# A change to a kernel

A Trainium2 kernel in raw Bass. Each change is traced through the code before it is run; then its result is given, and at the end why.

## The inputs

From the reference program:

~~~python
D_MODEL = 1024
BATCH = 1
SEQ = 512
DEPTH = 2
A_HEADS = 4
A_HEAD_DIM = 128
IDX_HEADS = 8
IDX_DIM = 64
TOPK_MAX = 256
Q_BLOCK = 128
B_HEADS = 4
B_HEAD_DIM = 128
CONV_WIDTH = 4
GDN_CHUNK = 64
C_HEADS = 4
C_KEY_DIM = 64
C_VAL_DIM = 128
RET_CHUNK = 64
D_FF = 4 * D_MODEL
ROPE_THETA = 10000.0
EPS = 1e-6
N_BRANCH = 3
A_W = A_HEADS * A_HEAD_DIM
B_W = B_HEADS * B_HEAD_DIM
C_W = C_HEADS * C_VAL_DIM
C_QK = C_HEADS * C_KEY_DIM
IN_WIDTHS = (A_W, A_HEAD_DIM, A_HEAD_DIM, IDX_HEADS * IDX_DIM, IDX_DIM, IDX_HEADS,
             B_W, B_W, B_W, B_HEADS, B_HEADS, B_W,
             C_QK, C_QK, C_W, C_W,
             N_BRANCH * D_MODEL)
IN_WIDTH = sum(IN_WIDTHS)
kernel_name = "hybrid_dsa_gdn_retention_gated_merge"
_drawn_inputs = setup_inputs
def setup_inputs(seed: int = 0) -> dict:
    key = jax.random.key(seed)
    ks = jax.random.split(key, 16)
    f32 = jnp.float32
    def gain(k, width):
        return 1.0 + 0.05 * jax.random.normal(k, (DEPTH, width), f32)
    x = jax.random.normal(ks[0], (BATCH, SEQ, D_MODEL), f32)
    ln_mix_pre = gain(ks[1], D_MODEL)
    w_in = jax.random.normal(ks[2], (DEPTH, D_MODEL, IN_WIDTH), f32) * D_MODEL ** -0.5
    gdn_conv = jax.random.normal(ks[3], (DEPTH, CONV_WIDTH, 3 * B_W), f32) * CONV_WIDTH ** -0.5
    gdn_a_log = jnp.log(jax.random.uniform(ks[4], (DEPTH, B_HEADS), f32, 1.0, 16.0))
    dt_init = jnp.exp(jax.random.uniform(ks[5], (DEPTH, B_HEADS), f32, math.log(1e-3), math.log(1e-1)))
    gdn_dt_bias = dt_init + jnp.log(-jnp.expm1(-dt_init))
    gdn_norm = gain(ks[6], B_HEAD_DIM)
    w_branch = jax.random.normal(ks[7], (DEPTH, A_W + B_W + C_W, D_MODEL), f32) * A_W ** -0.5
    w_out = jax.random.normal(ks[8], (DEPTH, D_MODEL, D_MODEL), f32) * D_MODEL ** -0.5
    ln_mix_post = gain(ks[9], D_MODEL)
    ln_mlp_pre = gain(ks[10], D_MODEL)
    w_up = jax.random.normal(ks[11], (DEPTH, D_MODEL, D_FF), f32) * D_MODEL ** -0.5
    w_down = jax.random.normal(ks[12], (DEPTH, D_FF, D_MODEL), f32) * D_FF ** -0.5
    ln_mlp_post = gain(ks[13], D_MODEL)
    return {"x": x, "ln_mix_pre": ln_mix_pre, "w_in": w_in, "gdn_conv": gdn_conv,
            "gdn_a_log": gdn_a_log, "gdn_dt_bias": gdn_dt_bias, "gdn_norm": gdn_norm,
            "w_branch": w_branch, "w_out": w_out, "ln_mix_post": ln_mix_post,
            "ln_mlp_pre": ln_mlp_pre, "w_up": w_up, "w_down": w_down, "ln_mlp_post": ln_mlp_post}
def setup_inputs(seed=0):
    import zlib
    import numpy as np
    out = dict(_drawn_inputs(seed))
    spreads = {}
    factors = {}
    for name, (base, spread) in spreads.items():
        noise = np.random.default_rng([zlib.crc32(name.encode()), seed]).standard_normal(out[name].shape)
        drawn = base * np.exp(spread * noise) if base else spread * noise
        out[name] = __import__('jax').numpy.asarray(drawn.astype(out[name].dtype))
    for name, factor in factors.items():
        out[name] = (out[name] * factor).astype(out[name].dtype)
    return out
~~~

## The kernel

This version passes the check below. Parts that the changes do not touch are left out, as marked.

~~~python
from collections import Counter
from contextlib import ExitStack
import numpy as np
import concourse.bass as bass
from concourse import mybir
F32 = mybir.dt.float32
F32R = mybir.dt.float32r
ALU = mybir.AluOpType
ACT = mybir.ActivationFunctionType
AX = mybir.AxisListType
P = 128
D = 1024
S = 512
DEPTH = 2
KT = D // P
ST = S // P
# ... lines 17 to 54 left out
for _name, _w in (("ident", P), ("ones", P), ("cosA", S), ("sinA", S), ("cosI", S), ("sinI", S), ("cosR", S), ("sinR", S), ("decay", H * S),
# ... lines 56 to 66 left out
def tables():
# ... lines 68 to 84 left out
    put("ident", np.eye(P))
# ... lines 86 to 96 left out
def schedule():
    prefix = [("norm",), ("misc",)]
# ... lines 99 to 302 left out
    before = ("mgate", "A", 3)
# ... lines 304 to 317 left out
        before = ("merge", "A", j)
    fin("B", lambda h: ("act", "oT", ST - 1), ("dve", "z", H - 1))
    later = {n: [] for n in todo}
    for n, (_, after, _) in todo.items():
# ... lines 322 to 352 left out
        t, after, _ = todo[n]
# ... lines 354 to 504 left out
                [("il", s[1], 2 * s[2] + i) for i in range(2)] if k == "index" else \
                [("p1" if k == "left" else "ro" if k == "rv" else k, *(s[1:2] if k == "rv" else s[1:]))]
            for name, b in zip(names, TAKEN[s]):
                use(name, b)
        elif k in ("unit", "va_turn", "misc_turn", "fin", "gcum", "rows"):
            use(s)
        elif k in ("rv", "av") and s[2] == 0:
            use(("ro" if k == "rv" else "ao", s[1]), 3)
    return uses, list(last)
MID, BEFORE_OUT = bank_plan()
RET = {(_h, _m): 2 * (ST * (_h // 2) + _m) + _h % 2 for _h in range(H) for _m in range(ST)}
FIN = {(_b, _h): 4 * _i + _h + 1 for _i, _b in enumerate("CB") for _h in range(H)}
def dense_plan():
    uses, drain = {}, []
    def use(name, signals):
        uses[name] = len(drain)
        drain.extend(signals)
    for s in PE_ORDER:
        k = s[0]
        if k == "conv":
            use(s, [("conv", s[1] + 1)])
        elif k == "misc":
            use(s, [("misc_T", 3)] * 2)
        elif k == "va":
            use(s, [("va_T", 1)])
        elif k == "rot" and s[1] != 4:
            use(s, [("rot_copy", s[1] + 1)])
        elif k == "cv":
            if s[1] == 0:
                use(s, [("cv_in", t + 1) for t in range(ST)])
        elif k in ("cg", "z"):
            use(s, [(k + "_w", s[1] + 1)])
        elif k == "gate":
            use(s, [("gateC", s[2] + 1)])
        elif k == "mergeC":
            use(s, [("gy", 2 * s[1] + 1), ("gy", 2 * s[1] + 2)])
        elif k == "merge":
            n = 8 * "AB".index(s[1]) + 2 * s[2]
            use(s, [("gy", KT + n + 1), ("gy", KT + n + 2)])
        elif k == "mgate":
            use(s, [("gtanh", 8 * "AB".index(s[1]) + s[2] + 1)])
    assert len(drain) % 4 == 0
    use("out1", [("gained", 2 * t + 2) for t in range(ST)])
    return uses, drain
DENSE, DRAIN = dense_plan()
def build(nc, ws, wo, par, post, tab, x_in, out, rows_d, mt_d, x_d, xt_d):
    with ExitStack() as ctx:
        def sb(name, shape, dt=F32, where=ctx):
            return where.enter_context(nc.sbuf_tensor(name, shape, dt))
        sems, seen_by = {}, {e: {} for e in ("act", "dve")}
# ... lines 555 to 561 stand in the diff
            return sems[name]
        def inc(name, n=1, times=1):
            counted[name] += n * times
            return sem(name), n
        def on(name, v, of=None):
            return sem(name), v + (per_layer[name] * (layer if of is None else of) if name in per_layer else before[name])
        kept = {n: ctx.enter_context(nc.semaphore(n)) for n in ("basics_in", "x_saved", "blank_saved", "tables_in", "pars_in")}
        tabs = sb("tabs", [P, NTAB])
        pars = sb("pars", [P, NPAR])
        a_hi = sb("a_hi", [P, KT, S], F32R)
        a_lo = sb("a_lo", [P, KT, S], F32R)
        raw = sb("raw", [P, 2, SLAB])
        w_hi = sb("w_hi", [P, 2, SLAB], F32R)
        w_lo = sb("w_lo", [P, 2, SLAB], F32R)
        wide = sb("wide", [P, ST, D])
        wt = wide[:].rearrange("p t (a s) -> p (t a) s", a=2)
        gt = sb("gt", [P, 4, S])
        small = sb("small", [P, 512])
        sqs = sb("sqs", [P, 2, S])
        post2 = sqs[:].rearrange("p a s -> p (a s)")
        x = sb("x", [P, ST, D])
        xw = x[:].rearrange("p t (a s) -> p (t a) s", a=2)
        with ExitStack() as mix:
            qkv = sb("qkv", [P, CONVS, S], where=mix)
            qa = sb("qa", [P, H, S], where=mix)
            ka = sb("ka", [P, S], where=mix)
            va = sb("va", [P, ST, P], where=mix)
            iq = sb("iq", [P, H, S], where=mix)
            ik = sb("ik", [P, S], where=mix)
            oc = sb("oc", [P, H, S], where=mix)
            bw = sb("bw", [P, 10, S], where=mix)
            with ExitStack() as u:
                cqk = sb("cqk", [P, 4, S], where=u)
                cv = sb("cv", [P, ST, S], where=u)
                rp = sb("rp", [P, 2, S], where=u)
            with ExitStack() as u:
                sc = sb("sc", [P, S], where=u)
                work = sb("work", [P, S], where=u)
                rl = sb("rl", [P, 2, S], where=u)
                negb = sb("negb", [P, S], where=u)
                pr = sb("pr", [P, H, S], where=u)
                pt = sb("pt", [P, 2, S], where=u)
            with ExitStack() as u:
                y_hi = sb("y_hi", [P, H, S], F32R, where=u)
                y_lo = sb("y_lo", [P, H, S], F32R, where=u)
                mt = sb("mt", [P, 3, S], where=u)
        with ExitStack() as o:
            pg = sb("pg", [P, D], where=o)
            s_hi = sb("s_hi", [P, len(STAYING), SLAB], F32R, where=o)
# ... lines 611 to 622 left out
        def T(name, i=0, w=None):
            a, n = TAB[name]
            w = w or n
            return tabs[:, a + i * w:a + (i + 1) * w]
# ... lines 627 to 629 left out
        iw = small[:, 16:48]
        ab, nab, bb_ = small[:, 48:64], small[:, 64:80], small[:, 80:96]
        e1, l1, eb, sp = small[:, 96:112], small[:, 112:128], small[:, 128:144], small[:, 144:160]
        gg, beta, gc = small[:, 160:176], small[:, 176:192], small[:, 192:208]
        ea, bhalf, b1 = small[:, 208:212], small[:, 212:228], small[:, 228:244]
        eglast, gdif, egl, egc, kps = (small[:, 408 + 16 * i:424 + 16 * i] for i in range(5))
        mx8 = small[:, 264:272]
        rmax, nmax, rsum, rinv = (small[:, 272 + 4 * i:276 + 4 * i] for i in range(4))
        bneg = small[:, 288:289]
        ghalf = small[:, 289:290]
        def norm_cols(norm, t):
            at = 296 + 28 * ("post_mix", "pre_mlp", "post_mlp", "pre_mix").index(norm) + 7 * t
            return [small[:, at + i:at + i + 1] for i in range(7)]
        def act_norm(act, sig, own):
            def squares(norm, t, part, src):
                if "any_sq" in sig.seen:
                    own(sig.seen["any_sq"])
                n = src.shape[-1] // S
                sq = gt[:, 0:n, :].rearrange("p a s -> p (a s)")
                sig(act.activation(sq, src, ACT.Square, accum_out=norm_cols(norm, t)[part]), "sq_" + norm)
                sig.seen["any_sq"] = "sq_" + norm
            def root(norm, t, parts):
                cols = norm_cols(norm, t)
                if parts == 2:
                    act.wait_ge(*on("sum_" + norm, t + 1))
                else:
                    own("sq_" + norm)
                v = cols[2 if parts == 2 else 0]
                sig(act.activation(cols[5], v, ACT.Ln, scale=1.0 / D, bias=EPS), "ln")
                own("ln")
                sig(act.activation(cols[4], cols[5], ACT.Exp, scale=-0.5), "r_" + norm)
            return squares, root
        def dve_norm(dve, sig, own):
            def total(norm, t, at):
                cols = norm_cols(norm, t)
                dve.wait_ge(*on("sq_" + norm, at))
                sig(dve.tensor_tensor(cols[2], cols[0], cols[1], ALU.add), "sum_" + norm)
            def rstd(norm, t, parts, of=None):
                cols = norm_cols(norm, t)
                dve.wait_ge(*on("r_" + norm, t + 1, of))
                v = cols[2 if parts == 2 else 0]
                sig(dve.tensor_scalar(cols[3], v, -0.5 / D, -0.5 * EPS, ALU.mult, ALU.add), "rstd")
                own("rstd")
                sig(dve.scalar_tensor_tensor(out=cols[5], in0=cols[4], scalar=cols[3], in1=cols[4],
                                             op0=ALU.mult, op1=ALU.mult), "rstd")
                own("rstd")
                sig(dve.scalar_tensor_tensor(out=cols[6], in0=cols[5], scalar=1.5, in1=cols[4],
                                             op0=ALU.add, op1=ALU.mult), "rstd")
                own("rstd")
                return cols[6]
# ... lines 680 to 687 stand in the diff
            return total, rstd, diagonal, scaled
        def signals(eng, who):
            seen = seen_by[who]
            def sig(ins, name):
                seen[name] = seen.get(name, 0) + 1
                ins.then_inc(*inc(name))
            def own(name):
                eng.wait_ge(sem(name), seen[name])
            sig.seen = seen
            return seen, sig, own
        MT, AT = [bw[:, n, :] for n in range(ST)], [bw[:, ST + n, :] for n in range(ST)]
        eg = [bw[:, 8 + i, :] for i in range(2)]
        B = {"misc": bw[:, 8, :], "va": bw[:, 9, :], "rows": bw[0:2 * ST * H, 8, 0:P], "Kp": bw[:, 8, :], "St": bw[:, 9, :]}
        gcr, br_ = [xw[:, n, :] for n in range(ST)], [xw[:, ST + n, :] for n in range(ST)]
        for i in range(2):
            for j, n in enumerate(("X", "XT")):
                B[n, i] = xw[:, 2 * i + j, :]
            for j, n in enumerate(("CT", "P1")):
                B[n, i] = xw[:, 4 + 2 * j + i, :]
        blk, yb, ytb = xw[:, 4, 0:S // 2], xw[:, 4, S // 2:], xw[:, 5, 0:S // 2]
        ytmp = xw[:, 5, S // 2:S // 2 + BASE * BASE // 4]
        last_of_chunk = xw[:, 0:ST, :].rearrange("p t (h c) -> p t h c", h=H)[:, :, :, P - 1]
        def square(ap):
            return ap.rearrange("p (i j) -> p i j", i=BASE)
        def in_blocks(dram):
            return bass.AP(dram.tensor, 0, [[BPITCH, P], [P, BASE], [1, BASE]])
        def in_rows(dram, n):
            return bass.AP(dram.tensor, n * H * HPITCH, [[P, P], [HPITCH, H], [1, P]])
        def heads(ap):
            return ap.rearrange("p (h c) -> p h c", h=H)
        def over(ap, n):
            return ap.unsqueeze(2).broadcast_to([P, H, n])
        def each(ap):
            return ap.unsqueeze(1).broadcast_to([P, H, P])
        def blocks(ap, l, odd):
            return ap.rearrange("p (m two b) -> p m two b", two=2, b=2 ** l)[:, :, odd, :]
        def packed(ps, l):
            return ps[:, 0:S // 2].rearrange("p (m b) -> p m b", b=2 ** l)
        def cut(n):
            return slice(n * P, (n + 1) * P)
        def rot_dest(r):
            if r < 4:
                return cqk[:, r, :], "R"
            if r == 4:
                return ik[:], "I"
            if r < 9:
                return iq[:, r - 5, :], "I"
            if r == 9:
                return ka[:], "A"
# ... lines 737 to 758 left out
                return [("rows_T", 1)]
            if k == "kk":
                return [("MT", a[0] + 1)]
            if k == "kq":
                return [("AT", a[0] + 1)]
            if k == "kn":
                return [("K", a[0] + 1)]
            if k == "vn":
                return [("vb", a[0] + 1)]
            if k == "p1":
                return [(f"P1{a[0] % 2}", level_count(*a))]
            if k == "xx":
                return [(f"X{a[0] % 2}", (LEVELS - 1 - FIRST) * (a[0] // 2) + a[1] - FIRST + 1)]
            if k == "xt":
                return [(f"XT{a[0] % 2}", level_count(*a))]
            if k == "wT":
                return [("wTn", a[0])]
            if k == "v2":
                return [("vnew", a[0] + 1)]
            if k == "oT":
                return [("ob", a[0] + 1)]
            if k == "st":
                return [("St", a[0] + 1)]
            if k == "il":
                return [("relu", LOGITS[a[0]] + a[1] + 1)]
            if k == "as":
                return [("smax", H * TURN[a[0]] + a[1] + 1)]
            if k == "pt":
                return [("pt", SPREAD[a[0]] + a[1] + 1)]
            if k == "ao":
                return [("oa", TURN[a[0]] + 1)]
            if k == "fin":
                return [("fin_ln", FIN[a])]
            raise ValueError(name)
        def mid(eng, name):
            if name[0] == "hT":
                eng.wait_ge(*on("h_turned", name[1] + 1))
                return (psD + psM)[name[1]]
            if name[0] == "ro":
                eng.wait_ge(*on("ret_pv", RET[name[1], ST - 1] + 1))
            elif name[0] == "ao":
                eng.wait_ge(*on("att_pv", SPREAD[name[1]] + name[1] + 1))
            else:
                eng.wait_ge(*on("small_done", MID[name][1]))
            return psM[MID[name][0]]
        def slab(eng, step, i=0):
            eng.wait_ge(*on("slab_done", SLAB_OF[step, i] + 1))
        def dbank(step, i=0):
            return psD[(DENSE[step] + i) % 4]
        def x1_T(t, k):
# ... lines 809 to 815 stand in the diff
            dve.wait_ge(*on("w_hi", n + 1, l))
            if l or n > 1:
                dve.wait_ge(*on("slab_done", n - 1, l))
            dve.tensor_tensor(w_lo[:, s, :], raw[:, s, :], w_hi[:, s, :].bitcast(F32), ALU.subtract) \
# ... lines 820 to 827 stand in the diff
                    if t == ST - 1:
                        ins.then_inc(*inc("h_turned"))
                if layer and t == ST - 2:
                    ins.then_inc(*inc("slab_done"))
        with nc.Block() as block:
            @block.sync
            def _(sp):
                basics = 2 * P
                sp.dma_start(tabs[:, 0:basics], tab[:, 0:basics]).then_inc(kept["basics_in"], 16)
                for t in range(ST):
                    sp.dma_start(x[:, t, :], x_in[:, t * D:(t + 1) * D]).then_inc(sem(f"x_in{t}"), 16)
                for s in range(2):
                    sp.dma_start(raw[:, s, :], ws[s]).then_inc(sem(f"raw_in{s}"), 16)
                sp.dma_start(pars[:], par[0]).then_inc(kept["pars_in"], 16)
                for t in range(ST):
                    sp.wait_ge(sem(f"x_in{t}"), 16)
                    sp.dma_start(out[:, t * D:(t + 1) * D], x[:, t, :]).then_inc(kept["x_saved"], 16)
                for s in range(2):
                    sp.wait_ge(sem("split"), s + 1)
                    sp.dma_start(raw[:, s, :], ws[2 + s]).then_inc(sem(f"raw_in{s}"), 16)
                sp.dma_start(tabs[:, basics:], tab[:, basics:]).then_inc(kept["tables_in"], 16)
                with sp.Fori(2, DEPTH * NSLAB // 2) as it:
                    for s in range(2):
                        sp.wait_ge(sem("split"), it * 2 + (s - 1))
                        sp.dma_start(raw[:, s, :], ws[bass.ds(it * 2 + s, 1)].rearrange("a p n -> (a p) n")) \
                            .then_inc(sem(f"raw_in{s}"), 16)
            @block.scalar
            def _(act):
                seen, sig, own = signals(act, "act")
                squares, root = act_norm(act, sig, own)
                act.preload_act_table_set("natural_log_exp_and_others")
                for t in range(ST):
                    act.wait_ge(sem(f"x_in{t}"), 16)
                    squares("pre_mix", t, 0, x[:, t, :])
                    root("pre_mix", t, 1)
            @block.vector
            def _(dve):
                seen, sig, own = signals(dve, "dve")
# ... lines 866 to 872 stand in the diff
                def round_(s):
                    pool.tensor_tensor(w_hi[:, s, 0:1], raw[:, s, 0:1], T("ones")[:, 0:1], ALU.mult)
                    pool.tensor_scalar(w_hi[:, s, 1:], raw[:, s, 1:], 1.0, 1.0, ALU.mult, ALU.mult) \
                        .then_inc(sem("w_hi"), 1)
                pool.wait_ge(kept["basics_in"], 16)
                for i in range(4):
                    s = i % 2
                    pool.wait_ge(sem(f"raw_in{s}"), 16 * (i // 2 + 1))
                    if i >= 2:
                        pool.wait_ge(sem("slab_done"), i - 1)
                    round_(s)
                pool.memset(cqk[:], 0.0).then_inc(sem("blank"), 1)
                with pool.Fori(2, DEPTH * NSLAB // 2) as it:
                    for s in range(2):
                        pool.wait_ge(sem("slab_done"), it * 2 + (s - 1))
                        pool.wait_ge(sem(f"raw_in{s}"), it * 16 + 16)
                        round_(s)
            for layer in range(DEPTH):
                @block.tensor
                def _(pe):
                    def passes(out, lhi, llo, rhi, rlo, start, stop):
                        pe.matmul(out, lhi, rhi, start=start, stop=False)
                        pe.matmul(out, lhi, rlo, start=False, stop=False)
                        return pe.matmul(out, llo, rhi, start=False, stop=stop)
                    def tslab(out, s, ka_=KT, off=0, step=P, y=False, n=P, ks=None, cols=slice(0, S)):
                        ins = None
                        hi, lo = (y_hi, y_lo) if y else (a_hi, a_lo)
                        for k in ks or range(ka_):
                            c = slice(k * step + off, k * step + off + n)
                            ins = passes(out, w_hi[:, s, c], w_lo[:, s, c], hi[:, k, cols], lo[:, k, cols],
                                         k == 0, k == ka_ - 1)
                        return ins
                    def nslab(outs, s, k0, ks, n, first, last, hi=a_hi, lo=a_lo, ts=range(ST), w=(w_hi, w_lo)):
                        ins = None
                        for t in ts:
                            for k in range(ks):
                                c = slice(k * (SLAB // ks), k * (SLAB // ks) + n)
                                ins = passes(outs[t], hi[:, k0 + k, cut(t)], lo[:, k0 + k, cut(t)],
                                             w[0][:, s, c], w[1][:, s, c],
                                             first and k == 0, last and k == ks - 1)
                        return ins
                    def slab_in(step, i=0):
                        return ring(SLAB_OF[step, i])
                    def ring(n):
                        pe.wait_ge(*on("split", n + 1))
                        return slot(n)
                    def slot(n):
                        return (layer * NSLAB + n) % 2
                    def bank(u):
# ... lines 922 to 934 left out
                    def by_heads(name, lhs, rhs):
                        ps = small_bank(name)
                        for h in range(H):
                            ins = pe.matmul(ps[:, cut(h)], lhs(h), rhs(h), start=True, stop=True)
                        small_done(ins)
                    def halves(name, lhs, rhs, l, odd):
                        ps = small_bank(name)
                        for h in range(H):
                            ins = pe.matmul(ps[:, h * P // 2:(h + 1) * P // 2], lhs[:, cut(h)],
                                            blocks(rhs[:, cut(h)], l, odd), start=True, stop=True)
                        small_done(ins)
                    def turn_heads(name, src):
                        ps = small_bank(name)
                        for h in range(H):
                            ins = pe.transpose(ps[:, cut(h)], src(h), T("ident"))
# ... lines 950 to 977 left out
                    def misc_turn():
                        pe.wait_ge(*on("misc_T", 1))
                        ps = small_bank(("misc_turn",))
                        for t in range(ST):
                            ins = pe.transpose(ps[:, t * NMISC:(t + 1) * NMISC], B["misc"][IK:IK + NMISC, cut(t)],
                                               T("ident")[IK:IK + NMISC, IK:IK + NMISC])
                        small_done(ins)
                    def gcum():
# ... lines 986 to 988 left out
                        small_done(pe.matmul(ps[:, 0:ST * H], T("tri"), gg, start=True, stop=True))
                    def va_():
                        dense_T(("va",))
                    def va_turn():
                        pe.wait_ge(*on("va_T", 1))
                        turn_heads(("va_turn",), lambda t: B["va"][:, cut(t)])
# ... lines 995 to 997 left out
                    def unit(j):
# ... lines 999 to 1002 left out
                        small_done(pe.matmul(ps[:, :], T("ones"), sqs[:, j % 2, :], start=True, stop=True))
# ... lines 1004 to 1009 left out
                    def rs(a, m):
                        pe.wait_ge(*on("rot_done", 4))
                        banks = [small_bank(("rs", 2 * a + i, m)) for i in range(2)]
                        for i, ps in enumerate(banks):
                            hp = slice(64 * i, 64 * i + 64)
                            small_done(pe.matmul(ps[:, 0:S - m * P], cqk[hp, 2 + a, cut(m)],
                                                 cqk[hp, a, m * P:], start=True, stop=True))
                    def rv(h, m):
# ... lines 1018 to 1021 left out
                        pe.matmul(o[:, m * P:], cv[:, m, cut(h)], rp[:, i % 2, 0:S - m * P],
                                  start=m == 0, stop=m == ST - 1).then_inc(*inc("ret_pv", 1))
                    def kB(h, n):
                        return qkv[:, h, cut(n)]
                    def rows():
                        pe.wait_ge(*on("gc", 1))
                        ps = small_bank(("rows",))
                        small_done(pe.transpose(ps[0:2 * ST * H, 0:P], small[:, 176:208], T("ident")))
                    def vn(n):
                        pe.wait_ge(*on("unit_done", 2 * H))
                        pe.wait_ge(*on("silu", CONVS))
                        turn_heads(("vn", n), lambda h: qkv[:, 2 * H + h, cut(n)])
# ... lines 1034 to 1036 left out
                    def kq(n):
                        by_heads(("kq", n), lambda h: kB(h, n), lambda h: qkv[:, H + h, cut(n)])
                    def kn(n):
                        turn_heads(("kn", n), lambda h: kB(h, n))
                    def left(n, l):
# ... lines 1042 to 1048 left out
                        by_heads(("p1", n, l), lambda h: B["CT", i][:, cut(h)], lambda h: B["X", i][:, cut(h)])
# ... lines 1050 to 1060 left out
                    def xt(n, l):
                        if l == LEVELS - 1:
                            right("xt", n, l)
                        else:
                            for s, v in drained(("xx", n, l)):
                                pe.wait_ge(*on(s, v))
                            turn_heads(("xt", n, l), lambda h: B["X", n % 2][:, cut(h)])
                    def scan_w(n):
                        pe.wait_ge(*on(f"XT{n % 2}", level_count(n, LEVELS - 1)))
                        pe.wait_ge(*on("Kp", n))
                        by_heads(("wT", n), lambda h: B["Kp"][:, cut(h)], lambda h: B["XT", n % 2][:, cut(h)])
                    def scan_v(n):
# ... lines 1073 to 1078 left out
                        for h in range(H):
                            ins = pe.matmul(ps[:, cut(h)], B["XT", n % 2][:, cut(h)], qkv[:, 2 * H + h, cut(n)],
                                            start=True, stop=n == 0)
                            if n:
                                ins = pe.matmul(ps[:, cut(h)], B["P1", n % 2][:, cut(h)], B["St"][:, cut(h)],
                                                start=False, stop=True)
                        small_done(ins)
                    def scan_o(n):
# ... lines 1087 to 1090 left out
                        for h in range(H):
                            ins = pe.matmul(ps[:, cut(h)], MT[n][:, cut(h)], AT[n][:, cut(h)],
                                            start=True, stop=n == 0)
                            if n:
                                ins = pe.matmul(ps[:, cut(h)], B["St"][:, cut(h)], qkv[:, H + h, cut(n)],
                                                start=False, stop=True)
                        small_done(ins)
                    def st(n):
                        pe.wait_ge(*on("vnew", n + 1))
                        pe.wait_ge(*on("Kpp", n + 1))
                        by_heads(("st", n), lambda h: kB(h, n), lambda h: MT[n][:, cut(h)])
                    def index(tb, a):
                        pe.wait_ge(*on("rot_done", 9))
                        banks = [small_bank(("il", tb, 2 * a + i)) for i in range(2)]
                        for i, ps in enumerate(banks):
                            hp = slice(64 * i, 64 * i + 64)
                            small_done(pe.matmul(ps[:, 0:(tb + 1) * P], iq[hp, a, cut(tb)],
                                                 ik[hp, 0:(tb + 1) * P], start=True, stop=True))
                    def as_(tb, h):
                        pe.wait_ge(*on("rot_done", ROTS))
                        ps = small_bank(("as", tb, h))
                        small_done(pe.matmul(ps[:, 0:(tb + 1) * P], qa[:, h, cut(tb)], ka[:, 0:(tb + 1) * P],
                                             start=True, stop=True))
                    def pt_(tb, m):
                        pe.wait_ge(*on("prob", H * (TURN[tb] + 1)))
                        turn_heads(("pt", tb, m), lambda h: pr[:, h, cut(m)])
# ... lines 1117 to 1123 left out
                    def fin(br, h):
                        pe.wait_ge(*on("fin_sq", FIN[br, h]))
                        ps = small_bank(("fin", br, h))
                        small_done(pe.matmul(ps[:, :], T("ones"), fin_parts(br, h)[2], start=True, stop=True))
# ... lines 1128 to 1175 left out
                    def turn_x1(t):
                        for i in range(2):
# ... lines 1178 to 1185 left out
                            for k in range(KT // 2 * i, KT // 2 * (i + 1)):
                                if t < READY:
                                    ins = pe.transpose(x1_T(t, k), wide[:, t, cut(k)], T("ident"))
                                else:
                                    ins = pe.matmul(x1_T(t, k), x[:, t, cut(k)], wide[:, t, 0:P], start=True, stop=True)
# ... lines 1191 to 1263 left out
                def _(act):
# ... lines 1265 to 1270 left out
                    def norm():
                        act.wait_ge(kept["pars_in"], 16 * (layer + 1))
                        hi_T("hT", 0, par_("gmix"))
                    def silu(j):
# ... lines 1275 to 1278 left out
                        if layer == 0 and j == 3:
# ... lines 1280 to 1345 left out
                    def rows_in():
                        act.wait_ge(kept["x_saved"], 16 * ST * (layer + 1))
# ... lines 1348 to 1365 left out
                    def k_(n):
                        sig(act.copy(qkv[:, 0:H, cut(n)], heads(mid(act, ("kn", n))[:, :])), "K")
# ... lines 1368 to 1398 left out
                    def scan_o(n):
                        act.wait_ge(*on("qs", n + 1))
                        sig(act.copy(qkv[:, H:2 * H, cut(n)], heads(mid(act, ("oT", n))[:, :])), "ob")
# ... lines 1402 to 1422 left out
                    def attend(tb):
                        sig(act.copy(qa[:, :, cut(tb)], heads(mid(act, ("ao", tb))[:, :])), "oa")
# ... lines 1425 to 1477 left out
                    steps = {"norm": norm, "silu": silu, "decays": decays, "va": va_, "rot": rot,
# ... lines 1479 to 1485 left out
                    for kind, *args in ACT_ORDER:
# ... lines 1487 to 1494 left out
                        if kind == "split" and args == ["B", H - 1]:
                            act.dma_start(x[:].rearrange("p t d -> p (t d)"), out).then_inc(*inc("x_back", 16))
                            act.dma_start(pg[:],
                                          post[layer][:, 0:D]) \
                                .then_inc(*inc("gain_in", 16))
                            act.wait_ge(*on("y_lo", 3 * H))
                            for j in range(len(STAYING)):
                                act.dma_start(s_raw[:, j, :],
                                              wo[layer * len(STAYING + ENDING) + j]) \
# ... lines 1504 to 1509 left out
                    def hi_x1(t):
                        for k in range(KT):
                            act.wait_ge(*on("x1_turned", 2 * t + k // (KT // 2) + 1))
                            sig(act.activation(a_hi[:, k, cut(t)], x1_T(t, k), ACT.Copy,
# ... lines 1514 to 1531 left out
                    if layer < DEPTH - 1:
                        act.dma_start(pars[:], par[layer + 1]).then_inc(kept["pars_in"], 16)
                    act.wait_ge(*on("x1", ST))
                    act.dma_start(post2, post[layer][:, D:2 * D]).then_inc(*inc("gain2_in", 16))
                    for j in range(len(ENDING)):
                        act.dma_start(e_raw[:, j, :], wo[layer * len(STAYING + ENDING) + len(STAYING) + j]) \
# ... lines 1538 to 1548 left out
                    for t in range(ST):
                        act.wait_ge(*on(f"acc_free{t}", GROUPS))
                        squares("post_mlp", t, 0, wide[:, t, 0:S])
                    def half1(t):
                        act.wait_ge(*on(f"hid_free{t}", GROUPS))
                        squares("post_mlp", t, 1, wide[:, t, S:D])
                    half1(0)
                    root("post_mlp", 0, 2)
                    for t in range(ST):
                        if layer < DEPTH - 1:
                            act.wait_ge(*on("x2", t + 1))
                            squares("pre_mix", t, 0, x[:, t, :])
                        if t < ST - 1:
                            half1(t + 1)
                        if layer < DEPTH - 1:
                            root("pre_mix", t, 1)
# ... lines 1565 to 1568 left out
                def _(dve):
                    seen, sig, own = signals(dve, "dve")
                    total, rstd, diagonal, scaled = dve_norm(dve, sig, own)
# ... lines 1572 to 1578 left out
                    def norm():
                        dve.wait_ge(kept["pars_in"], 16 * (layer + 1))
# ... lines 1581 to 1625 left out
                    def rot(r):
# ... lines 1627 to 1633 left out
                        sig(dve.tensor_tensor(dst, dbank(("rot", r))[:, :], T("cos" + kind), ALU.mult), "rot_cos")
                    def turn(r):
# ... lines 1636 to 1638 left out
                        if r == 4:
                            dve.wait_ge(*on("misc_T", 3))
                            sig(dve.tensor_tensor(dst, dst, T("cos" + kind), ALU.mult), "rot_sin")
                        sig(dve.tensor_tensor(other, other, T("sin" + kind), ALU.mult), "rot_sin")
# ... lines 1643 to 1647 left out
                    def rp_(h, m):
# ... lines 1649 to 1652 left out
                        sig(dve.tensor_tensor(rp[:, i % 2, 0:w], ps[:, 0:w], T("decay", h, S)[:, 0:w],
# ... lines 1654 to 1658 left out
                    def decay(n):
# ... lines 1660 to 1662 left out
                        for h in range(H):
                            row = gcr[n][:, cut(h)]
                            sig(dve.scalar_tensor_tensor(out=row, in0=row, scalar=gc[:, n * H + h:n * H + h + 1],
                                                         in1=T("cap"), op0=ALU.subtract, op1=ALU.min), "emin")
                    def vb_(n):
                        hh = slice(n * H, (n + 1) * H)
                        ps = mid(dve, ("vn", n))
                        sig(dve.tensor_tensor(qkv[:, 2 * H:, cut(n)], heads(ps[:, :]), over(bhalf[:, hh], P),
# ... lines 1671 to 1677 left out
                    def at_(n):
# ... lines 1679 to 1681 left out
                        q = qkv[:, H:2 * H, cut(n)]
# ... lines 1683 to 1702 left out
                    def level(n, l):
                        sig(dve.tensor_tensor(heads(B["CT", n % 2]), heads(MT[n]), each(T("level", l - FIRST, P)),
# ... lines 1705 to 1729 left out
                    def kp_(n):
# ... lines 1731 to 1735 left out
                        sig(dve.tensor_tensor(heads(B["Kp"]), qkv[:, 0:H, cut(n)], over(egl[:, n * H:(n + 1) * H], P),
                                              ALU.mult), "Kp")
                    def kpp(n):
                        k = qkv[:, 0:H, cut(n)]
# ... lines 1740 to 1759 left out
                    def index(tb, i):
# ... lines 1761 to 1769 left out
                        if i == IH - 1:
                            own("score")
                            sig(dve.tensor_tensor(sc[:, cut(tb)], sc[:, cut(tb)], T("maskadd"), ALU.add), "score")
# ... lines 1773 to 1785 left out
                    def smax(tb, h):
                        w = slice(0, (tb + 1) * P)
                        bias = negb[:, w] if tb else T("maskadd")
# ... lines 1789 to 1855 left out
                    steps = {"norm": norm, "conv": conv, "silu": silu, "misc_turn": misc_turn, "decays": decays, "gcum": gcum,
# ... lines 1857 to 1874 left out
                    def gained(t, half):
                        dve.wait_ge(*on("sq_post_mix", 2 * t + half + 1))
                        w = slice(half * S, (half + 1) * S)
                        sig(dve.tensor_tensor(wide[:, t, w], (psM, psD)[half][t][:, :], gain[:, w], ALU.mult), "gained")
                    def lo_x1(t):
                        for k in range(KT):
                            if k % (KT // 2) == 0:
                                dve.wait_ge(*on("a_hi", 2 * KT + KT * t + k + KT // 2))
                            sig(dve.scalar_tensor_tensor(out=a_lo[:, k, cut(t)], in0=x1_T(t, k),
                                                         scalar=par_("gmlp")[:, k:k + 1], in1=f32(a_hi[:, k, cut(t)]),
                                                         op0=ALU.mult, op1=ALU.subtract), "a_lo")
                    for t in range(ST):
# ... lines 1887 to 1890 left out
                        r = rstd("post_mix", t, 2)
                        own("gained")
                        sig(dve.scalar_tensor_tensor(out=x[:, t, :], in0=wide[:, t, :], scalar=r,
                                                     in1=x[:, t, :], op0=ALU.mult, op1=ALU.add), "x1")
                        if t < READY:
                            scaled("pre_mlp", t)
                        else:
                            diagonal("pre_mlp", t)
# ... lines 1899 to 1903 left out
                    def lo_ahead(n, s, times):
                        s = (layer * NSLAB + SL_MLP + s) % 2
# ... lines 1906 to 1924 left out
                    def add_half0(g):
                        dve.wait_ge(*on("slab_done", g * PER_GROUP + (SL_MLP + FG + 8)))
                        for t in range(ST):
                            w = wide[:, t, 0:S]
                            if g:
                                ins = dve.tensor_tensor(w, w, psM[t][:, :], ALU.add)
                            else:
                                ins = dve.tensor_copy(w, psM[t][:, :])
                            ins.then_inc(*inc(f"acc_free{t}", 1))
                    def add_half1(g, t):
                        if t < ST - 1 or g == GROUPS - 1:
                            dve.wait_ge(*on("down_tile", g * (ST - 1) + (t + 1)))
                        else:
                            dve.wait_ge(*on("slab_done", g * PER_GROUP + (SL_MLP + PER_GROUP)))
                        w = wide[:, t, S:D]
                        if g:
                            ins = dve.tensor_tensor(w, w, psD[t][:, :], ALU.add)
                        else:
                            ins = dve.tensor_copy(w, psD[t][:, :])
                        ins.then_inc(*inc(f"hid_free{t}", 1))
                    def lo_down(g, slabs):
                        for m in slabs:
                            lo_slab(dve, SL_MLP + g * PER_GROUP + FG + m + 2)
                    for g in range(GROUPS - 1):
                        hidden(g)
                        lo_down(g, range(FG // 2))
                        add_half0(g)
                        lo_down(g, range(FG // 2, FG - 1))
                        for t in range(ST):
                            add_half1(g, t)
                        lo_down(g, [FG - 1])
                        for t in range(ST):
                            dve.wait_ge(*on(f"acc_free{t}", g + 1))
                            dve.wait_ge(*on(f"hid_free{t}", g + 1))
                    def gained2(t, half):
                        dve.wait_ge(*on("sq_post_mlp", ST * half + t + 1))
                        w = slice(half * S, (half + 1) * S)
                        sig(dve.tensor_tensor(wide[:, t, w], wide[:, t, w], post2[:, w], ALU.mult), "gained2")
                    hidden(GROUPS - 1)
                    for j in range(len(ENDING)):
                        dve.wait_ge(*on("e_hi", j + 1))
                        sig(dve.tensor_tensor(e_lo[:, j, :], e_raw[:, j, :], f32(e_hi[:, j, :]), ALU.subtract), "e_lo")
                    lo_down(GROUPS - 1, range(FG // 2))
                    add_half0(GROUPS - 1)
                    dve.wait_ge(*on("gain2_in", 16))
                    for t in range(ST):
                        gained2(t, 0)
                    lo_down(GROUPS - 1, range(FG // 2, FG // 2 + 2))
                    if layer < DEPTH - 1:
                        lo_slab(dve, 0, layer + 1)
                    for t in range(ST):
# ... lines 1976 to 1990 stand in the diff
                        for t in range(ST):
                            for half in range(2):
                                sp.wait_ge(*on("x2", 2 * t + half + 1))
                                sp.dma_start(out[:, t * D + half * S:t * D + (half + 1) * S], x[:, t, half * S:(half + 1) * S]) \
                                    .then_inc(kept["x_saved"], 16)
                        sp.wait_ge(kept["x_saved"], 16 * ST * (DEPTH + 2))
                before.update(counted - before)
def lay_out(i, a, holds):
    f = np.float32
    w_in = a["w_in"][i]
    matrices = {"in": w_in, "branch": a["w_branch"][i], "out": a["w_out"][i], "up": a["w_up"][i],
                "down": a["w_down"][i],
                "misc": np.concatenate([w_in[:, I_K:I_K + IK], w_in[:, I_W:I_W + IH], w_in[:, B_A:B_A + 2 * H]], 1)}
    slabs = np.zeros((len(holds), P, SLAB), f)
    for to, (name, k0, ks, c0, n) in zip(slabs, holds):
        to.reshape(P, ks, SLAB // ks)[:, :, :n] = \
            matrices[name][k0 * P:(k0 + ks) * P, c0:c0 + n].reshape(ks, P, n).transpose(1, 0, 2)
    return slabs
def kernel(**inputs):
    import concourse.bacc as bacc
    from concourse.bass_utils import run_bass_kernel_spmd as run
    a = {n: np.asarray(v) for n, v in inputs.items()}
    f = np.float32
    ws = np.concatenate([lay_out(i, a, HOLDS) for i in range(DEPTH)])
    wo = np.concatenate([lay_out(i, a, STAYING + ENDING) for i in range(DEPTH)])
    par = np.zeros((DEPTH, P, NPAR), f)
    for i in range(DEPTH):
        for n, v in (("gmix", a["ln_mix_pre"][i].reshape(KT, P).T), ("gmlp", a["ln_mlp_pre"][i].reshape(KT, P).T),
                     ("conv", a["gdn_conv"][i].reshape(CW, 3, H, P)[:, [1, 0, 2]].reshape(CW, CONVS, P)
                      .transpose(2, 1, 0).reshape(P, -1)),
                     ("gnorm", a["gdn_norm"][i][:, None]), ("alog", np.broadcast_to(a["gdn_a_log"][i], (P, H))),
                     ("dtb", np.broadcast_to(a["gdn_dt_bias"][i], (P, H)))):
            par[i, :, PAR[n][0]:PAR[n][0] + PAR[n][1]] = v
    post = np.stack([np.concatenate([np.broadcast_to(a["ln_mix_post"][i], (P, D)),
                                     np.broadcast_to(a["ln_mlp_post"][i], (P, D))], 1) for i in range(DEPTH)])
    xs = np.ascontiguousarray(a["x"].reshape(ST, P, D).transpose(1, 0, 2).reshape(P, ST * D))
    arrays = {"in_ws": ws, "in_wo": wo, "in_par": par, "in_post": np.ascontiguousarray(post), "in_tab": tables(), "in_x": xs}
    nc = bacc.Bacc("TRN2", target_bir_lowering=False, num_devices=1, dynamic_dma_scratch_size=1024)
    args = [nc.dram_tensor(n, v.shape, F32, kind="ExternalInput").ap() for n, v in arrays.items()]
    out = nc.dram_tensor("out", (P, ST * D), F32, kind="ExternalOutput").ap()
    scratch = [nc.dram_tensor(n, s, F32, kind="Internal").ap()
               for n, s in (("rows_d", (2 * ST * H, P)), ("mt_d", (P, BPITCH)), ("x_d", (P, BPITCH)),
                            ("xt_d", (P, BPITCH)))]
    build(nc, *args, out, *scratch)
    r = run(nc, [arrays], core_ids=[0])
    return np.asarray(r.results[0]["out"]).reshape(P, ST, D).transpose(1, 0, 2).reshape(1, S, D)
~~~

## The check

Each version is built for the chip and then run in the instruction-level simulator with its race detector on. The run must end, and the outputs must be finite and agree with the reference within bounds. A version can fail by a data race, a semaphore race, a deadlock, NaN or inf, wrong values, a read of memory that it has not written, or a refusal by the build. The simulator fills memory that was never written with NaN and refuses most reads of bytes that still belong to an earlier tile. The race detector takes semaphore waits and drains, with what follows from them, as order. Queue order serves between TensorE's matmuls and transposes, except in the row-tile case below; on another engine it does not order a compute instruction's write after an earlier compute instruction's read, whatever the distance. It also counts as data races, when nothing orders them, two engines on one PSUM bank and 32-partition quadrant, reads included; two matmuls from different row tiles of one tiling mode into one bank and quadrant; and two Pool instructions in which different Q7 cores both read or both write the same 16 partitions, the cores being counted from each operand's start partition. A wait on an engine's compute instruction covers its earlier compute instructions. Most reads of SBUF or PSUM bytes last written under another tensor's name are refused, padding included.

## Change 1, to the kernel above

~~~diff
--- before.py
+++ after.py
@@ -555,7 +555,7 @@
         counted, before = Counter(), Counter()
         layer = 0
         per_layer = {"slab_done": NSLAB, "split": NSLAB, "w_hi": NSLAB, "a_hi": (2 + ST) * KT, "a_lo": (2 + ST) * KT,
-                     "h_turned": KT, "r_pre_mix": ST, "diag_pre_mix": ST}
+                     "h_turned": KT, "r_pre_mix": ST, "rows_pre_mix": 2 * ST}
         def sem(name):
             if name not in sems:
                 sems[name] = ctx.enter_context(nc.semaphore(name))
@@ -680,8 +680,8 @@
             def diagonal(norm, t, of=None):
                 r = rstd(norm, t, 1, of)
                 sig(dve.tensor_scalar(wide[:, t, 0:P], T("ident"), r, None, ALU.mult), "diag_" + norm)
-            def scaled(norm, t):
-                r = rstd(norm, t, 1)
+            def scaled(norm, t, of=None):
+                r = rstd(norm, t, 1, of)
                 for half in range(2):
                     w = slice(half * S, (half + 1) * S)
                     sig(dve.tensor_scalar(wide[:, t, w], x[:, t, w], r, None, ALU.mult), "rows_" + norm)
@@ -809,7 +809,7 @@
             banks = (psM[0:2], psD[0:2], psM[0:2], psM[2:4])[t]
             return banks[k // (KT // 2)][:, cut(k % (KT // 2))]
         def scaled_T(pe, ps, t, k):
-            return pe.matmul(ps[:, cut(t)], x[:, t, cut(k)], wide[:, t, 0:P], start=True, stop=True)
+            return pe.transpose(ps[:, cut(t)], wide[:, t, cut(k)], T("ident"))
         def lo_slab(dve, n, of=None):
             l = layer if of is None else of
             s = (l * NSLAB + n) % 2
@@ -820,8 +820,10 @@
                 .then_inc(*inc("split"))
         def activation_T(pe):
             for t in range(ST):
-                pe.wait_ge(*on("diag_pre_mix", t + 1))
+                pe.wait_ge(*on("rows_pre_mix", 2 * t + (1 if t == ST - 1 else 2)))
                 for k in range(KT) if t == ST - 1 else (4, 5, 6, 7, 0, 1, 2, 3):
+                    if t == ST - 1 and k == KT // 2:
+                        pe.wait_ge(*on("rows_pre_mix", 2 * t + 2))
                     if layer and t == 0:
                         pe.wait_ge(*on(f"acc_free{k - ST}" if k >= ST else f"hid_free{k}", 0))
                     ins = scaled_T(pe, (psD + psM)[k], t, k)
@@ -866,7 +868,7 @@
                 total, rstd, diagonal, scaled = dve_norm(dve, sig, own)
                 dve.wait_ge(kept["basics_in"], 16)
                 for t in range(ST):
-                    diagonal("pre_mix", t)
+                    scaled("pre_mix", t)
                 lo_slab(dve, 0)
             @block.gpsimd
             def _(pool):
@@ -1976,15 +1978,15 @@
                         add_half1(GROUPS - 1, t)
                         total("post_mlp", t, ST + t + 1)
                         gained2(t, 1)
-                        if t and layer < DEPTH - 1:
-                            diagonal("pre_mix", t - 1, layer + 1)
                         r = rstd("post_mlp", t, 2)
                         own("gained2")
                         for w in (slice(0, D),) if layer < DEPTH - 1 else (slice(0, S), slice(S, D)):
                             sig(dve.scalar_tensor_tensor(out=x[:, t, w], in0=wide[:, t, w], scalar=r,
                                                          in1=x[:, t, w], op0=ALU.mult, op1=ALU.add), "x2")
+                        if t and layer < DEPTH - 1:
+                            scaled("pre_mix", t - 1, layer + 1)
                     if layer < DEPTH - 1:
-                        diagonal("pre_mix", ST - 1, layer + 1)
+                        scaled("pre_mix", ST - 1, layer + 1)
                 if layer == DEPTH - 1:
                     @block.sync
                     def _(sp):
~~~

### Trace

1. The diff, hunk by hunk.
- Hunk 1: `per_layer` loses `"diag_pre_mix": ST` and gains `"rows_pre_mix": 2 * ST` (8 per layer).
- Hunk 2: `scaled` gains the argument `of`, passed on to `rstd`.
- Hunk 3: `scaled_T` becomes `pe.transpose` of `wide[:, t, cut(k)]` with `T("ident")` into `ps[:, cut(t)]`. TensorE no longer reads `x` here.
- Hunk 4: `activation_T` waits on `rows_pre_mix` in place of `diag_pre_mix`, with a second wait at `k == KT // 2` for the last tile.
- Hunk 5: the prologue DVE calls `scaled("pre_mix", t)`, which reads `x[:, t, :]` and writes all of `wide[:, t, :]`.
- Hunk 6: at the end of layer 0, `scaled("pre_mix", ..., layer + 1)` replaces `diagonal` and moves behind the `x2` update.

2. Semaphore counts. Does each wait match an increment? `scaled` signals `rows_pre_mix` twice per tile. The prologue gives 1..8, and the end of layer 0 gives 9..16. `on` adds `8 * layer`.
- Layer 0: t=0 waits for 2, t=1 for 4, t=2 for 6, t=3 for 7 and then 8 at k=4.
- Layer 1: 10, 12, 14, 15, 16.
All increments come from one DVE stream, so each value names one instruction. Every value is reached, provided DVE's own waits are met. In `scaled`, the wait on another engine is for `r_pre_mix` at `t + 1 + 4 * of`, unchanged in value.

3. Coverage of TensorE's reads of `wide`. Half 0 is columns 0..511 (k = 0..3) and half 1 is 512..1023 (k = 4..7). For t < 3 the order starts at k=4, and the wait `2 * t + 2` covers both halves. For t = 3 the order is `range(KT)`: value 7 covers half 0 for k = 0..3, and value 8 is awaited before k=4. Each read is of bytes that `scaled` wrote under the name `wide`.

4. Legality and value. `pe.transpose` takes an fp32 128×128 slice from SBUF, with output in a PSUM column range of 128 fp32. That fits one bank. `T("ident")` arrives under `basics_in`; DVE waits on it before its first `scaled`, and TensorE follows through `rows_pre_mix`. The old result was xᵀ·diag(r), and the new one is (x·r)ᵀ, the same quantity. The Trainium skill, "PSUM — Partial Sum Buffer", states that a first-flag write clears the written bits and not the data, so four tiles packed into one bank keep their values when nothing accumulates. The banks and their readers (`h_turned`) are untouched.

5. New DVE read of `x` in the prologue. Is the load complete? ACT runs `act.wait_ge(sem(f"x_in{t}"), 16)`, then `squares` and `root`, which signals `r_pre_mix`. DVE's `rstd` waits `on("r_" + norm, t + 1, of)`. The chain closes for t = 0..3. The concurrent `x_saved` DMA only reads `x`. The writes to `wide` are its first in the kernel, so no earlier access competes.

6. Later writers of `x` and `wide` in each layer. `xw` aliases `x` and is overwritten during mixing, and `wt` aliases `wide`. DVE's reads of `x` are covered by TensorE's waits on `rows_pre_mix`, so anything ordered after the last `h_turned` or a later TensorE signal is ordered after them. TensorE's read of `wide` now spans all 1024 columns. The writers that name `wt` lie in lines left out. `h_turned` fires only in tile 3, after every transpose of tiles 0..2, and MATMULs complete in program order by the Trainium skill, "TensorE: Matmul & The Clock Gate". No printed line writes `wt` ahead of that, so this place yields no fault on the printed code.

7. End of layer 0: DVE's read of `x` in `scaled`. The `x2` instruction for tile t writes `x[:, t, :]` and signals `x2` = t+1. ACT runs `act.wait_ge(*on("x2", t + 1))`, `squares("pre_mix", t, 0, x[:, t, :])` and `root("pre_mix", t, 1)`. DVE's `rstd` waits `r_pre_mix` ≥ 4 + t + 1. The Trainium skill, "VectorE: DVE Perf Modes", warns that a same-engine read after write needs a semaphore. Here the semaphore chain x2 → ACT → `r_pre_mix` supplies it. The scalar `r` is covered by `own("rstd")`.

8. Write after read on `wide[:, t, :]`, now the whole row. The latest of the earlier accesses are these:
- The DVE `x2` instruction reads `in0=wide[:, t, w]` over `slice(0, D)`. It is ordered before `scaled` by the chain of step 7, since the wait on `x2` is on that very instruction.
- `gained2`, `add_half0` and `add_half1` on DVE precede it, and `own("gained2")` stands before `x2`.
- ACT's `squares("post_mlp", ...)` of both halves precede `root("pre_mix", t, 1)` in ACT's stream, and a wait on `r_pre_mix` covers ACT's earlier compute instructions.
All three classes are ordered for tiles 0..3, columns 128..1023 included.

9. Can the moved call deadlock? DVE trip t needs `sq_post_mlp` 4+t+1, then `r_post_mlp` t+1, emits `x2` t+1, and then needs `r_pre_mix` of tile t−1. ACT trip t waits for `x2` t+1, squares, runs `half1(t + 1)`, then `root("pre_mix", t, 1)`.
- t=0: DVE emits `x2`=1 with no `scaled`. ACT's `half1(1)` needs `hid_free1`, which `add_half1` gives at the head of DVE trip 1.
- t=1: DVE needs `r_post_mlp` 2. Its root is in lines 1565 to 1568, left out. The old code had the same `rstd("post_mlp", t, 2)` wait, preceded by the `r_pre_mix` wait.
- Moving the `r_pre_mix` wait later in DVE only lets `x2` come sooner. ACT's `root("pre_mix", t − 1)` needs only `x2` = t and `hid_free{t}`, both emitted before the moved call.
- t=3: `scaled` of tile 2 follows `x2`=4, and `scaled` of tile 3 waits for ACT trip 3, which needs only `x2`=4.
No cycle forms.

10. Shared `small` columns. `norm_cols` separates each norm and tile by 7 columns, so `rstd("post_mlp", t)` and `rstd("pre_mix", t − 1)` use disjoint bytes, and swapping their order creates no overlap. The layer-1 rewrite of the `pre_mix` columns follows the prologue's reads by a whole layer of waits.

11. Removed waits. With `diagonal("pre_mix")` go its `rstd` waits, which `scaled` repeats, and `diag_pre_mix`, whose only printed waiter is replaced. One semaphore name replaces another, and no buffer is added. TensorE's PSUM guards `acc_free`/`hid_free` at t = 0 remain. The `slab_done` increment still rides on the last instruction of tile 2, now a transpose, while `h_turned` rides on those of tile 3, so no instruction carries two increments.

12. Weighing. No step reached a fault: counts agree, reads are covered, and no cycle appears. The riskiest new access is the full-row write of `wide[:, t, w]` in `scaled` at the end of layer 0, after DVE's own read in the `x2` instruction. It is closed by `dve.wait_ge(*on("r_" + norm, t + 1, of))`, which follows ACT's `act.wait_ge(*on("x2", t + 1))`. The residual risk is a `wt` writer in the omitted lines racing the wider TensorE read. The version is expected to pass.

Verdict before the run: it passes the check (chance of passing: 87 in 100).

### Result

The version passed the check.

## Why change 1 passed

A near version deadlocked:

~~~text
DeadlockException: Deadlock detected!
simulate(): machine quiescent with 54 timeline(s) still parked — deadlock:
  core 0 I-180: parked on SemWait { wait: SyncWait { sync_type: semaphore, id: 118, ant_name: Some("slab_done"), wait_mode: sem_ge_imm, wait_value: Some(1), wait_reg: None }, receive_overhead_ns: 35 }
  core 0 I-213: parked on SemWait { wait: SyncWait { sync_type: semaphore, id: 120, ant_name: Some("diag_pre_mix"), wait_mode: sem_ge_imm, wait_value: Some(1), wait_reg: None }, receive_overhead_ns: 29 }
[cut]
~~~

From that version to this one:

~~~diff
--- before.py
+++ after.py
@@ -821,6 +821,8 @@
         def activation_T(pe):
             for t in range(ST):
-                pe.wait_ge(*on("diag_pre_mix", t + 1))
+                pe.wait_ge(*on("rows_pre_mix", 2 * t + (1 if t == ST - 1 else 2)))
                 for k in range(KT) if t == ST - 1 else (4, 5, 6, 7, 0, 1, 2, 3):
+                    if t == ST - 1 and k == KT // 2:
+                        pe.wait_ge(*on("rows_pre_mix", 2 * t + 2))
                     if layer and t == 0:
                         pe.wait_ge(*on(f"acc_free{k - ST}" if k >= ST else f"hid_free{k}", 0))
~~~

The place most easily broken is the handoff from DVE to TensorE at the start of each layer. After the change, `diagonal("pre_mix", ...)` is no longer called, so nothing increments `diag_pre_mix`; `scaled` signals `rows_pre_mix` twice per tile instead. The deciding rule comes from the code: every awaited value must be given by some instruction, and must cover the bytes read.

The near version kept `pe.wait_ge(*on("diag_pre_mix", t + 1))`. Its message shows I-213 parked on `diag_pre_mix` with value 1, the wait of layer 0, tile 0. I-180, parked on `slab_done` 1, is likely Pool's `pool.wait_ge(sem("slab_done"), i - 1)` at i = 2, stuck behind TensorE.

This version waits with `pe.wait_ge(*on("rows_pre_mix", 2 * t + (1 if t == ST - 1 else 2)))`: 2, 4, 6, 7 in layer 0, then 8 at `k == KT // 2`; 10, 12, 14, 15, 16 in layer 1. DVE gives 1..8 and 9..16. Tiles 0..2 start at k = 4 and need both halves; tile 3 starts at k = 0, where 7 covers columns 0..511 and 8 the rest. No run of a version that lacks only the second wait is shown.

The wider write to `wide` follows DVE's `x2` read through ACT's `on("x2", t + 1)` and `r_pre_mix`.

The trace in hindsight. Steps 2, 3 and 11 decided it: the values 2, 4, 6, 7, 8 and 10, 12, 14, 15, 16 recount correctly, and step 11 noted that the printed waiter of `diag_pre_mix` is replaced, the line the near version lacked. Steps 7 and 8 closed the new accesses at the end of layer 0. Step 6 rested on left-out writers of `wt`, step 9 on the left-out root of `r_post_mlp`, and step 11 on unseen waiters of `diag_pre_mix`. The pass settles these for the checker: no race on `wide` was reported and no wait stayed unmet. It settles nothing about the chip.

To carry over. When a change replaces the instruction that signals a semaphore, search for every wait on the old name and recount the new values per tile and per layer. Where the producer signals in halves, match each wait to the columns that the consumer reads first.
